# A change to a kernel

A Trainium2 kernel in raw Bass. Each change is traced through the code before it is run; then its result is given, and at the end why.

## The inputs

From the reference program:

~~~python
D_MODEL = 1024
BATCH = 1
SEQ = 256
DEPTH = 2
N_A_LAYERS = DEPTH // 2
N_B_LAYERS = DEPTH - N_A_LAYERS
A_HEADS = 8
A_DK = 128
A_DV = 128
A_KEY_W = A_HEADS * A_DK
A_VAL_W = A_HEADS * A_DV
A_CONV_CH = 2 * A_KEY_W + A_VAL_W
A_IN_W = A_CONV_CH + A_VAL_W + 2 * A_HEADS
CONV_W = 4
CHUNK = 64
B_HEADS = 8
B_DH = 128
B_W = B_HEADS * B_DH
MOBA_BLOCK = 256
MOBA_TOPK = 3
Q_SUB = 32
N_BUCKETS = 32
MAX_DIST = 2048
EPS = 1e-6
N_MIXERS = 2
RET_HEADS = 4
RET_QK_DIM = D_MODEL // RET_HEADS
RET_V_DIM = 2 * D_MODEL // RET_HEADS
RET_QK_WIDTH = RET_HEADS * RET_QK_DIM
RET_WIDTH = RET_HEADS * RET_V_DIM
ROPE_BASE = 10000.0
ATT_HEADS = 16
ATT_HEAD_DIM = 2 * D_MODEL // ATT_HEADS
ATT_WIDTH = ATT_HEADS * ATT_HEAD_DIM
LEFT_CHUNKS = 8
BAND = (LEFT_CHUNKS + 1) * CHUNK
MAX_REL = 2 * CHUNK
N_RET_LAYERS = (DEPTH + 1) // 2
N_ATT_LAYERS = DEPTH // 2
_drawn_inputs = setup_inputs
def setup_inputs(seed=0):
    out = dict(first_inputs(seed))
    for name, value in second_inputs(seed + 1).items():
        if name != "x":
            out[name + "_2"] = value
    return out
def setup_inputs(seed=0):
    import zlib
    import numpy as np
    out = dict(_drawn_inputs(seed))
    spreads = {}
    factors = {'a_norm_g': 4.999,
     'a_out_norm_g': 8.0,
     'kv_norm_g': 8.0,
     'b_norm_g': 8.0,
     'rel_bias': 2.736,
     'final_norm_g': 4.723,
     'att_q_g_2': 7.877,
     'att_k_g_2': 7.725}
    for name, (base, spread) in spreads.items():
        noise = np.random.default_rng([zlib.crc32(name.encode()), seed]).standard_normal(out[name].shape)
        drawn = base * np.exp(spread * noise) if base else spread * noise
        out[name] = jnp.asarray(drawn.astype(out[name].dtype))
    for name, factor in factors.items():
        out[name] = (out[name] * factor).astype(out[name].dtype)
    return out
~~~

## The kernel

This version passes the check below. Parts that the changes do not touch are left out, as marked.

~~~python
import numpy as np
import concourse.bass as bass
from concourse import mybir
from contextlib import ExitStack
P = 128
S = 256
D = 1024
KT = D // P
HEADS = 8
DH = 128
EPS = 1e-6
F32 = mybir.dt.float32
# ... lines 13 to 19 left out
COLS = {}
# ... lines 21 to 24 left out
    COLS[_name] = _at
    _at += _n
N_COLS = _at
C_IDENT, C_CAUSAL, C_STRICT, C_ONEHOT, N_CONST = 0, 128, 256, 384, 640
LEVELS = 7
N_CHUNKS = 112
RAW = 3
UNITS = 4
# ... lines 33 to 42 left out
def two_blocks(nc, x_in, wts, ada_w, cols_in, const_in, lmask_in, w_ab, rel_b, rel_d, dtab, pos, out,
               scr_b, scr_d):
    ctx = ExitStack()
    with ctx:
        def sb(name, shape, dt=F32):
            return ctx.enter_context(nc.sbuf_tensor(name, shape, dt))
        def sem(name):
            return ctx.enter_context(nc.semaphore(name))
        raw = sb("raw", [P, RAW, KT, 256])
        whi = sb("whi", [P, UNITS, 4, 256], F32R)
        wlo = sb("wlo", [P, UNITS, 4, 256], F32R)
        hhi = sb("hhi", [P, KT, S], F32R)
        hlo = sb("hlo", [P, KT, S], F32R)
# ... lines 56 to 59 left out
        cols = sb("columns", [P, N_COLS])
        cst = sb("cst", [P, N_CONST])
        ones = sb("ones", [P, P])
        epsc = sb("epsc", [P, 2])
# ... lines 64 to 67 left out
        ident = cst[:, C_IDENT:C_IDENT + P]
        causal = cst[:, C_CAUSAL:C_CAUSAL + P]
        strict = cst[:, C_STRICT:C_STRICT + P]
# ... lines 71 to 81 left out
        qh, kh, zt = A(0, 8, S), A(2048, 8, S), A(4096, 8, S)
        vb = A(6144, 16, P)
        kdec, kbe = A(8192, 8, P), A(9216, 8, P)
        qkd = A(10240, 16, P)
        nt = A(12288, 16, P)
        tt = A(14336, 16, P)
        uu = A(16384, 16, P)
        hf_a, xsq_a = A(10240, 8, S), A(12288, 8, S)
        pre = A(14336, 6, 259)
        sq_a, rs_a = A(16384, 4, S), A(13312, 4, S)
        vsil = A(17920, 2, S)
        raw_a = A(12288, 4, S)
        st1, vn0, vn1, wt_ = A(12288, 8, P), A(13312, 8, P), A(14336, 8, P), A(2048, 8, P)
        osq, ors, oof = A(15360, 4, S), A(3072, 4, S), A(8192, 2, S)
        pp = ring[:, 0:1, :, :].rearrange("p a b c -> p (a b c)")[:, 0:1024].rearrange("p (a b) -> p a b", a=4)
        ee = ring[:, 1:2, :, :].rearrange("p a b c -> p (a b c)")[:, 0:512].rearrange("p (a b) -> p a b", a=4)
        ke = ring[:, 1:2, :, :].rearrange("p a b c -> p (a b c)")[:, 512:1024].rearrange("p (a b) -> p a b", a=4)
        r16 = sb("r16", [16, 2, S])
        rt16 = A(9216, 4, S, parts=16)
# ... lines 101 to 103 left out
        hc = sb("hc", [P, 5, 16])
# ... lines 105 to 122 left out
        sq4 = A(2048, 4, S)
        zs_c = A(6144, 8, S)
        fb = sb("fb", [16, 512])
        rcol = sb("rcol", [16, 1])
        ps = [ctx.enter_context(nc.psum_tensor(f"ps{i}", [P, 512], F32)) for i in range(8)]
        pj = [ps[0], ps[1]]
# ... lines 129 to 134 stand in the diff
        ab_in_sem = sem("ab_in")
        rel_in_sem = sem("rel_in")
        rel_d_in_sem = sem("rel_d_in")
        lmask_in_sem = sem("lmask_in")
        pos_in_sem = sem("pos_in")
        dtab_in_sem = sem("dtab_in")
        ones_ok_sem = sem("ones_ok")
        w_units_sem = sem("w_units")
        hi_ok_sem = sem("hi_ok")
        lo_ok_sem = sem("lo_ok")
        sq_ok_sem = sem("sq_ok")
        ss_ok_sem = sem("ss_ok")
        ss_read_sem = sem("ss_read")
# ... lines 148 to 151 left out
        dve_own_sem = sem("dve_own")
        ab_ok_sem = sem("ab_ok")
        rows_ok_sem = sem("rows_ok")
        scan_ok_sem = sem("scan_ok")
        rowsT_ok_sem = sem("rowsT_ok")
        bcol_ok_sem = sem("bcol_ok")
        conv_ok_sem = sem("conv_ok")
        qk_raw_sem = sem("qk_raw")
        qk_sq_sem = sem("qk_sq")
        qk_ok_sem = sem("qk_ok")
        vsil_ok_sem = sem("vsil_ok")
        vT_ok_sem = sem("vT_ok")
# ... lines 164 to 168 left out
        nt_ok_sem = sem("nt_ok")
        kT_ok_sem = sem("kT_ok")
        kcol_ok_sem = sem("kcol_ok")
# ... lines 172 to 187 left out
        egb_sem = sem("egb")
# ... lines 189 to 196 left out
        mask_ok_sem = sem("mask_ok")
# ... lines 198 to 205 left out
        pT_ok_sem = sem("pT_ok")
        pT_v_sem = sem("pT_v")
        fin_rope_sem = sem("fin_rope")
        rope_ok_sem = sem("rope_ok")
        sd_ok_sem = sem("sd_ok")
        out_ok_sem = sem("out_ok")
# ... lines 212 to 217 stand in the diff
        bank_free = [sem(f"bank_free{i}") for i in range(2)]
        block = ctx.enter_context(nc.Block())
        @block.sync
        def _(sp):
            sp.dma_start(x[:, 0:4, :], x_in[:, 0:4, :]).then_inc(x_in_sem, 16)
            sp.dma_start(x[:, 4:8, :], x_in[:, 4:8, :]).then_inc(x_in_sem, 16)
            sp.dma_start(cols[:, :], cols_in).then_inc(cols_in_sem, 16)
            for c in range(N_CHUNKS):
                if c >= RAW:
                    sp.wait_ge(lo_ok_sem, max(2 * (c - RAW) + 2, 0))
                sp.dma_start(raw[:, c % RAW, :, :].rearrange("p a b -> p (a b)"), wts[c]).then_inc(raw_in[c % RAW], 16)
                if c == 0:
                    sp.dma_start(cst[:, :], const_in).then_inc(const_in_sem, 16)
# ... lines 231 to 244 left out
            for b in range(2):
                sp.wait_ge(bank_free[b], N_JOBS // 2)
# ... lines 247 to 249 left out
        def _(pool):
            pool.memset(ones[:, :], 1.0).then_inc(ones_ok_sem, 1)
            pool.memset(epsc[:, 0:1], EPS).then_inc(ones_ok_sem, 1)
            pool.memset(epsc[:, 1:2], 1.0).then_inc(ones_ok_sem, 1)
            pool.memset(pre[:, :, 0:3], 0.0).then_inc(ones_ok_sem, 1)
            pool.memset(fb[0:8, 256:512], NEG).then_inc(ones_ok_sem, 1)
            pool.memset(rt16[:, 3, :], 1.0).then_inc(ones_ok_sem, 1)
            pool.wait_ge(lmask_in_sem, 16)
# ... lines 258 to 263 stand in the diff
                pool.tensor_tensor(b, b, sil[:, :].unsqueeze(2).to_broadcast([P, KT, P]), ALU.mult).then_inc(ada_step_sem, 1)
                pool.wait_ge(ada_step_sem, 3 * u + 1)
                pool.tensor_tensor(b[:, 0:4, :], b[:, 0:4, :], b[:, 4:8, :], ALU.add).then_inc(ada_step_sem, 1)
                pool.wait_ge(ada_step_sem, 3 * u + 2)
                pool.tensor_tensor(b[:, 0:2, :], b[:, 0:2, :], b[:, 2:4, :], ALU.add).then_inc(ada_step_sem, 1)
                pool.wait_ge(ada_step_sem, 3 * u + 3)
                if u >= 6:
                    pool.wait_ge(ada_used_sem, u - 5)
                pool.tensor_tensor(ada_sum[:, u % 6, :], b[:, 0, :], b[:, 1, :], ALU.add).then_inc(ada_mul_sem, 1)
            pool.wait_ge(bias_sb_sem, 1)
            pool.dma_start(scr_b.rearrange("p h t -> h p t"), fb[0:8, :].unsqueeze(1).to_broadcast([8, P, 512])).then_inc(scr_out_sem, 16)
# ... lines 275 to 285 left out
            pool.tensor_scalar(fb[:, 0:127], fb[:, 127:254], 0.0, fb[:, 127:128], ALU.mult, ALU.add).then_inc(boot_sem, 1)
            pool.tensor_scalar(fb[:, 384:512], fb[:, 255:383], 0.0, fb[:, 383:384], ALU.mult, ALU.add).then_inc(boot_sem, 1)
            pool.wait_ge(boot_sem, 2)
            pool.dma_start(scr_d.rearrange("p h t -> h p t"), fb[:, :].unsqueeze(1).to_broadcast([16, P, 512])).then_inc(scr_out_sem, 16)
# ... lines 290 to 294 left out
            for h0 in range(0, 16, 8):
                pool.dma_start(bias_d[:, h0:h0 + 8, 0:256], bass.AP(scr_d.tensor, 127 + 512 * h0, [[16 * 512 - 1, P], [512, 8], [1, 256]])).then_inc(bias_ok_sem, 16)
                pool.dma_start(bias_d[:, h0:h0 + 8, 256:384], bass.AP(scr_d.tensor, 255 + 512 * h0, [[16 * 512 - 1, P], [512, 8], [1, 128]])).then_inc(bias_ok_sem, 16)
# ... lines 298 to 301 left out
        def _(pe):
            own_ss = [0]
            def mm(o, l, r, start, stop, skip=True):
                return pe.matmul(o, l, r, start=start, stop=stop, skip_group_check=skip)
            def job(J, form, hi, lo, ready=None):
                bank = v2(pj[J % 2])
                pe.wait_ge(bank_free[J % 2], J // 2)
                cs = chunks_of(J)
                for n, c in enumerate(cs):
                    for half in range(2):
                        unit = 2 * c + half
                        pe.wait_ge(lo_ok_sem, unit + 1)
                        for kk in range(4):
                            k = 4 * half + kk
                            kx = 8 * n + k
                            if ready is not None and k % 2 == 0 and n == 0:
                                pe.wait_ge(h_ok_sem, ready + k // 2 + 1)
                            for t in range(2):
                                w = slice(t * P, t * P + P)
                                for a, (ws, hs) in enumerate(((whi, hi), (whi, lo), (wlo, hi))):
                                    first = n == 0 and k == 0 and t == 0 and a == 0
                                    last = n == len(cs) - 1 and k == KT - 1 and a == 2
                                    if form == "T":
                                        m = mm(bank[:, t, :], ws[:, unit % UNITS, kk, w], hs[:, kx, :], first, last)
                                    else:
                                        m = mm(bank[:, t, :], hs[:, kx, w], ws[:, unit % UNITS, kk, :], first, last)
                        m.then_inc(w_units_sem, 1)
            def sums(src, n, width, cnt_sem, cnt):
                pe.wait_ge(ss_read_sem, own_ss[0])
                for t in range(n):
                    if cnt_sem is not None:
                        pe.wait_ge(cnt_sem, cnt(t))
                    m = mm(ssb[:, 0:width], ones[:, :], src(t), t == 0, t == n - 1)
                m.then_inc(ss_ok_sem, 1)
                own_ss[0] += 1
            def ada(n):
                pe.wait_ge(mod_ok_sem, n)
                for u in range(6 * n, 6 * n + 6):
                    pe.wait_ge(ada_mul_sem, u + 1)
                    mm(ps[7][:, u % 6:u % 6 + 1], ada_sum[:, u % 6, :], ones[:, 0:1], True, True).then_inc(ada_used_sem, 1)
            pe.wait_ge(ones_ok_sem, 6)
            sums(lambda t: xsq_a[:, t, :], 8, S, sq_ok_sem, lambda t: t // 2 + 1)
            pe.wait_ge(const_in_sem, 16)
            def turn_values(i):
                pe.wait_ge(vsil_ok_sem, i + 1)
                pe.wait_ge(vb_ok_sem, i)
# ... lines 348 to 358 stand in the diff
                        m = mm(ps[3][0:16, 0:S], A(6144, 8, 16)[:, k, :], hf_a[:, k, :], k == 0, k == KT - 1)
# ... lines 360 to 401 stand in the diff
                    b = ps[2 + g]
                    if lv:
                        pe.wait_ge(t_ok_sem, max(4 * (lv - 1) + g + 1, 0))
                    for m4 in range(4):
                        blk = 4 * g + m4
# ... lines 407 to 412 stand in the diff
                        pe.wait_ge(u_ok_sem, max(4 * (lv - 1) + g + 1, 0))
                    pe.wait_ge(pe_v_sem, 4 * lv + g + 1)
# ... lines 415 to 420 stand in the diff
                    pe.wait_ge(t_ok_sem, k + 1)
                    pe.wait_ge(u_ok_sem, max(k - 1, 0))
# ... lines 423 to 428 stand in the diff
                    h = 4 * g + n
                    m = mm(ps[2 + g][:, n * P:n * P + P], uu[:, h, :], vb[:, h, :], True, True)
                m.then_inc(un_ok_sem, 1)
            for g in range(2):
                for n in range(4):
                    h = 4 * g + n
                    m = mm(ps[4 + g][:, n * P:n * P + P], kbe[:, h, :], uu[:, 8 + h, :], True, True)
                m.then_inc(wt_ok_sem, 1)
            for g in range(2):
                pe.wait_ge(vn_ok_sem, g + 1)
                for n in range(4):
                    h = 4 * g + n
                    m = mm(ps[6 + g][:, n * P:n * P + P], kdec[:, h, :], vn0[:, h, :], True, True)
# ... lines 442 to 450 left out
            pe.wait_ge(egb_sem, 2)
            for i in range(4):
# ... lines 453 to 461 left out
                sums(lambda t: osq[:, 2 * (i % 2):2 * (i % 2) + 2, :], 1, 512, o_sq_sem, lambda t: i + 1)
# ... lines 463 to 465 left out
            def x_sums(n):
                sums(lambda t: xsq[:, t, :], 8, S, sq_ok_sem, lambda t: 4 * n + t // 2 + 1)
# ... lines 468 to 567 left out
        def _(act):
            ss_n = [0]
            def ln_exp_set():
                act.add_instruction(mybir.InstLoadActFuncSet(name=nc.get_next_instruction_name(), act_func_set_id=6, ins=[], outs=[]))
            def high(c):
                if c >= N_CHUNKS:
                    return
                for half in range(2):
                    unit = 2 * c + half
                    act.wait_ge(raw_in[c % RAW], 16 * (c // RAW + 1))
                    act.wait_ge(w_units_sem, max(unit + 1 - UNITS, 0))
                    act.wait_ge(lo_ok_sem, max(unit + 1 - UNITS, 0))
                    act.activation(whi[:, unit % UNITS, :, :], raw[:, c % RAW, 4 * half:4 * half + 4, :], ACT.Copy).then_inc(hi_ok_sem, 1)
            def at_job(J):
                for c in chunks_of(J):
                    high(c + 1)
                act.wait_ge(w_units_sem, 2 * chunks_of(J)[-1] + 2)
            def bank(J):
                return v2(pj[J % 2])
            def bank_taken(e, J):
                e.wait_ge(bank_free[J % 2], J // 2 + 1)
            def rsqrt(dst, width, scale):
                ss_n[0] += 1
                act.wait_ge(ss_ok_sem, ss_n[0])
                act.activation(dst, ssb[:, 0:width] if len(dst.shape) == 2 else v2(ssb), ACT.Ln, scale=scale, bias=epsc[:, 0:1]).then_inc(ss_read_sem, 1)
                act.wait_ge(ss_read_sem, ss_n[0])
                act.activation(dst, dst, ACT.Exp, scale=-0.5).then_inc(rs_ok_sem, 1)
            def split_h(prep, src, dst):
                for t in range(4):
                    act.wait_ge(hf_ok_sem, 8 * prep + 2 * t + 2)
                    act.activation(dst[:, 2 * t:2 * t + 2, :], src[:, 2 * t:2 * t + 2, :], ACT.Copy).then_inc(hh_ok_sem, 1)
            def square_x(J0):
                for n in range(4):
                    J = J0 + n
                    for c in chunks_of(J):
                        high(c + 1)
# ... lines 604 to 607 left out
                act.activation(xsq_a[:, 2 * t:2 * t + 2, :], x[:, 2 * t:2 * t + 2, :], ACT.Square).then_inc(sq_ok_sem, 1)
            ln_exp_set()
            act.wait_ge(ones_ok_sem, 6)
            rsqrt(rs_a[:, 0, :], S, 1.0 / D)
            high(0)
            split_h(0, hf_a, hhi)
# ... lines 614 to 660 stand in the diff
                    act.activation(pp[:, g, :], ps[2 + g][:, 0:256], ACT.Copy).then_inc(pe_v_sem, 1)
# ... lines 662 to 667 stand in the diff
            for g in range(2):
                act.wait_ge(wt_ok_sem, g + 1)
                act.activation(wt_[:, 4 * g:4 * g + 4, :], v2(ps[4 + g], P), ACT.Copy).then_inc(wv_sem, 1)
            for g in range(2):
                act.wait_ge(vn1_ok_sem, g + 1)
                act.activation(vn1[:, 4 * g:4 * g + 4, :], v2(ps[2 + g], P), ACT.Copy).then_inc(vn1v_sem, 1)
            for i in range(4):
                p2 = slice(2 * (i % 2), 2 * (i % 2) + 2)
                act.wait_ge(o_ok_sem, i + 1)
                act.activation(osq[:, p2, :], v2(ps[4 + i % 2]), ACT.Square).then_inc(o_sq_sem, 1)
                act.wait_ge(o_split_sem, max(i - 1, 0))
                rsqrt(ors[:, p2, :], 512, 1.0 / DH)
            square_x(JOB_OUT_A)
            def attend(J0, pairs, soft0, v0, normed):
# ... lines 682 to 689 left out
                def turned(i):
                    for hh in range(2):
                        act.wait_ge(pT_ok_sem, 2 * (soft0 + i) + hh + 1)
                        act.activation(pt[:, hh, :], ps[5][:, 0:384], ACT.Copy).then_inc(pT_v_sem, 1)
# ... lines 694 to 696 left out
                for i in range(pairs):
# ... lines 698 to 703 left out
                    for k, (raw_, to) in enumerate(((qraw, qn), (kraw, kn))):
                        if k:
                            split_c(J + 1)
                        act.wait_ge(w_units_sem, 2 * chunks_of(J + k)[-1] + 2)
                        if normed:
                            act.activation(sqb[:, 2 * k:2 * k + 2, :], bank(J + k), ACT.Square).then_inc(qk_sq_sem, 1)
# ... lines 710 to 782 left out
        def _(dve):
            steps = [0]
            def own(ins):
                steps[0] += 1
                ins.then_inc(dve_own_sem, 1)
            rs_n = [0]
            def low(c):
                if c >= N_CHUNKS:
                    return
                for half in range(2):
                    unit = 2 * c + half
                    dve.wait_ge(hi_ok_sem, unit + 1)
                    dve.tensor_tensor(wlo[:, unit % UNITS, :, :], raw[:, c % RAW, 4 * half:4 * half + 4, :],
                                      whi[:, unit % UNITS, :, :].bitcast(F32), ALU.subtract).then_inc(lo_ok_sem, 1)
            def lows(J):
                for c in chunks_of(J):
                    low(c + 1)
            def sums_done(J):
                dve.wait_ge(w_units_sem, 2 * chunks_of(J)[-1] + 2)
            def bank(J):
                return v2(pj[J % 2])
            def next_rs():
                rs_n[0] += 1
                dve.wait_ge(rs_ok_sem, rs_n[0])
            def wide(v, n):
                return v.unsqueeze(1).to_broadcast([P, n, v.shape[-1]])
            def prepare(prep, gain, shift, f, rs, hi, lo):
                def lo_part(p):
                    dve.wait_ge(hh_ok_sem, 4 * prep + p + 1)
                    r = slice(2 * p, 2 * p + 2)
                    dve.tensor_tensor(lo[:, r, :], f[:, r, :], hi[:, r, :].bitcast(F32), ALU.subtract).then_inc(h_ok_sem, 1)
                dve.wait_ge(h_ok_sem, 4 * prep)
                for t in range(KT):
                    m = dve.scalar_tensor_tensor(out=f[:, t, :], in0=x[:, t, :], scalar=gain(t), in1=rs, op0=ALU.mult, op1=ALU.mult)
                    if shift is not None:
                        own(m)
                        dve.wait_ge(dve_own_sem, steps[0])
                        m = dve.tensor_scalar(f[:, t, :], f[:, t, :], shift(t), None, ALU.add)
# ... lines 821 to 824 left out
            def split_o(src, tile, n):
                dve.wait_ge(dve_own_sem, steps[0])
                r = slice(tile, tile + n)
                own(dve.tensor_copy(ohi[:, r, :], src))
                dve.wait_ge(dve_own_sem, steps[0])
                return dve.tensor_tensor(olo[:, r, :], src, ohi[:, r, :].bitcast(F32), ALU.subtract)
            dve.wait_ge(cols_in_sem, 16)
            next_rs()
# ... lines 833 to 839 stand in the diff
                    own(dve.tensor_scalar(dst[:, t, :], u[:, 3:259], col("conv", 4 * tile + 3), None, ALU.mult))
                    for j in (2, 1, 0):
                        dve.wait_ge(dve_own_sem, steps[0])
                        m = dve.scalar_tensor_tensor(out=dst[:, t, :], in0=u[:, j:j + S], scalar=col("conv", 4 * tile + j), in1=dst[:, t, :], op0=ALU.mult, op1=ALU.add)
                        if j:
                            own(m)
                    m.then_inc(conv_ok_sem, 1)
            def take_mod(i):
                dve.wait_ge(ada_used_sem, 6 * i + 6)
                a0 = COLS["ada_b"] + 6 * i
                dve.tensor_tensor(mod[:, 6 * i:6 * i + 6], ps[7][:, 0:6], cols[:, a0:a0 + 6], ALU.add).then_inc(mod_ok_sem, 1)
            def take_values(i):
                dve.wait_ge(vT_ok_sem, i + 1)
                for n in range(4):
# ... lines 854 to 869 stand in the diff
                        dve.wait_ge(ab_ok_sem, 1)
                        own(dve.tensor_scalar(rt16[:, 0, :], ps[3][0:16, 0:S], cols[0:16, COLS["rows"]:COLS["rows"] + 1], None, ALU.add))
                        dve.wait_ge(dve_own_sem, steps[0])
# ... lines 873 to 937 stand in the diff
                    dve.copy_predicated(T, lmask[:, lv, :].rearrange("p (a b) -> p a b", b=n), ps[2 + g][:, 256:512].rearrange("p (a b) -> p a b", b=n)).then_inc(t_ok_sem, 1)
            for g in range(2):
                dve.wait_ge(st_ok_sem, g + 1)
                dve.tensor_copy(st1[:, 4 * g:4 * g + 4, :], v2(ps[6 + g], P)).then_inc(stv_sem, 1)
            for i in range(4):
                p2 = slice(2 * (i % 2), 2 * (i % 2) + 2)
                next_rs()
                dve.wait_ge(o_split_sem, i)
                own(dve.scalar_tensor_tensor(out=oof[:, :, :], in0=v2(ps[4 + i % 2]), scalar=col("a_out"), in1=ors[:, p2, :], op0=ALU.mult, op1=ALU.mult))
                dve.wait_ge(dve_own_sem, steps[0])
                own(dve.tensor_tensor(oof[:, :, :], oof[:, :, :], zt[:, 2 * i:2 * i + 2, :], ALU.mult))
                split_o(oof[:, :, :], 2 * i, 2).then_inc(o_split_sem, 1)
            def add_x(J0, gate=None):
                for n in range(4):
# ... lines 952 to 954 left out
                    if gate is None:
                        dve.tensor_tensor(x[:, 2 * n:2 * n + 2, :], bank(J), x[:, 2 * n:2 * n + 2, :], ALU.add).then_inc(bank_free[J % 2], 1)
                    else:
# ... lines 958 to 960 left out
                        m.then_inc(bank_free[J % 2], 1)
            def attend(J0, pairs, soft0, bias, normed, modded):
# ... lines 963 to 973 left out
                def scale_p(i):
                    for hh in range(2):
# ... lines 976 to 978 left out
                        dve.wait_ge(dve_own_sem, steps[0])
# ... lines 980 to 1102 left out
            dve.wait_ge(dve_own_sem, steps[0])
# ... lines 1104 to 1109 left out
def shape_tables():
# ... lines 1111 to 1123 left out
    for lv in range(LEVELS):
# ... lines 1125 to 1134 left out
        dtab[:, h, 256:384] = full[P:, P:]
    inv = (1.0 / (np.float32(10000.0) ** (np.arange(0, 256, 2, dtype=np.float32) / np.float32(256)))).astype(np.float32)
    return cst, lmask.reshape(P, LEVELS * 64), dtab, inv
def laid_out(z):
    def split(w, rows0, cols0):
        return w[rows0:rows0 + D, cols0:cols0 + 256].reshape(KT, P, 256).transpose(1, 0, 2).reshape(P, KT * 256)
# ... lines 1141 to 1148 stand in the diff
        chunks.append(split(z["b_w_in"][0], 0, 256 * i))
        chunks.append(split(z["w_kv"], 0, 256 * i))
        chunks.append(split(z["b_w_in"][0], 0, 1024 + 256 * i))
        chunks.append(split(z["w_kv"], 0, 1024 + 256 * i))
    for n in range(4):
        chunks.append(split(z["b_w_out"][0], 0, 256 * n))
    w = z["ret_w_in_2"][0]
    for h in range(4):
        for c0 in (256 * h, 1024 + 256 * h, 4096 + 512 * h, 4096 + 512 * h + 256, 2048 + 512 * h, 2048 + 512 * h + 256):
            chunks.append(split(w, 0, c0))
# ... lines 1159 to 1175 left out
    rows = np.zeros((P, 2), np.float32)
    rows[0:8, 0] = z["a_dt_bias"][0]
    rows[0:8, 1] = z["a_log"][0]
    conv = z["a_conv_w"][0].reshape(4, 24, P).transpose(2, 1, 0).reshape(P, 96)
    cols = np.concatenate([down(z["a_norm_g"][0]), down(z["kv_norm_g"]), down(z["b_norm_g"][0]), down(z["final_norm_g"]),
# ... lines 1181 to 1211 left out
~~~

## The check

Each version is built for the chip and then run in the instruction-level simulator with its race detector on. The run must end, and the outputs must be finite and agree with the reference within bounds. A version can fail by a data race, a semaphore race, a deadlock, NaN or inf, wrong values, a read of memory that it has not written, or a refusal by the build. The simulator fills memory that was never written with NaN and refuses most reads of bytes that still belong to an earlier tile.

## Change 1, to the kernel above

~~~diff
--- before.py
+++ after.py
@@ -129,6 +129,8 @@
         ssb = ps[2]
         def v2(b, w=S):
             return b[:, :].rearrange("p (a b) -> p a b", b=w)
+        def group_banks(g):
+            return (ps[0], ps[1], ps[7], ps[2]) if g % 2 else (ps[3], ps[4], ps[5], ps[6])
         x_in_sem = sem("x_in")
         cols_in_sem = sem("cols_in")
         const_in_sem = sem("const_in")
@@ -212,6 +214,7 @@
         xn_ok_sem = sem("xn_ok")
         ce_sem = sem("ce")
         boot_sem = sem("boot")
+        tt_ok_sem = sem("tt_ok")
         rowsv_sem = sem("rowsv")
         raw_in = [sem(f"raw_in{i}") for i in range(RAW)]
         ada_in = [sem(f"ada_in{i}") for i in range(2)]
@@ -258,6 +261,9 @@
             for lv in range(LEVELS):
                 pool.tensor_copy(lmask[:, lv, :].rearrange("p (a b) -> p a b", a=4),
                                  mask_in[:, 64 * lv:64 * lv + 64].unsqueeze(1).to_broadcast([P, 4, 64])).then_inc(mask_ok_sem, 1)
+            pool.wait_ge(const_in_sem, 16)
+            pool.wait_ge(conv_ok_sem, 24)
+            pool.tensor_copy(tt[:, :, :], ident.unsqueeze(1).to_broadcast([P, 16, P])).then_inc(tt_ok_sem, 1)
             def ada_unit(u):
                 b = ring[:, u % 2, :, :]
                 pool.wait_ge(ada_in[u % 2], 16 * (u // 2 + 1))
@@ -348,11 +354,21 @@
                 for n in range(4):
                     m = pe.transpose(ps[3][:, n * P:n * P + P], vsil[:, n // 2, (n % 2) * P:(n % 2) * P + P], ident)
                 m.then_inc(vT_ok_sem, 1)
+            def key_sums(i):
+                sums(lambda t: sq_a[:, 2:4, :], 1, 512, qk_sq_sem, lambda t: 2 * i + 2)
             for i in range(4):
-                job(4 * i, "T", hhi, hlo, ready=0 if i == 0 else None)
+                job(3 * i, "T", hhi, hlo, ready=0 if i == 0 else None)
+                if i:
+                    key_sums(i - 1)
+                if i == 1:
+                    pe.wait_ge(scan_ok_sem, 1)
+                    for c in range(2):
+                        for r in range(2):
+                            m = pe.transpose(ps[5][:, c * 32 + 16 * r:c * 32 + 16 * r + 16], r16[:, r, c * P:c * P + P], ident[0:16, 0:16])
+                    m.then_inc(rowsT_ok_sem, 1)
                 if i:
                     turn_values(i - 1)
-                job(4 * i + 1, "T", hhi, hlo)
+                job(3 * i + 1, "T", hhi, hlo)
                 if i == 0:
                     pe.wait_ge(ab_in_sem, 16)
                     for k in range(KT):
@@ -360,42 +376,59 @@
                     m.then_inc(ab_ok_sem, 1)
                     pe.wait_ge(rel_in_sem, 16)
                     mm(ps[4][0:8, 0:S], A(8192, 8, parts=32), onehot, True, True).then_inc(bias_ps_sem, 1)
-                job(4 * i + 2, "T", hhi, hlo)
+                job(3 * i + 2, "T", hhi, hlo)
                 sums(lambda t: sq_a[:, 0:2, :], 1, 512, qk_sq_sem, lambda t: 2 * i + 1)
-                job(4 * i + 3, "T", hhi, hlo)
-                if i == 0:
-                    pe.wait_ge(scan_ok_sem, 1)
-                    for c in range(2):
-                        for r in range(2):
-                            m = pe.transpose(ps[5][:, c * 32 + 16 * r:c * 32 + 16 * r + 16], r16[:, r, c * P:c * P + P], ident[0:16, 0:16])
-                    m.then_inc(rowsT_ok_sem, 1)
-                sums(lambda t: sq_a[:, 2:4, :], 1, 512, qk_sq_sem, lambda t: 2 * i + 2)
+            job(12, "T", hhi, hlo)
+            key_sums(3)
             turn_values(3)
+            z_step = [0]
+            def z_part():
+                s = z_step[0]
+                z_step[0] += 1
+                J, unit, kk = 13 + s // 8, 26 + s // 4, s % 4
+                if s % 8 == 0:
+                    pe.wait_ge(bank_free[J % 2], J // 2)
+                if kk == 0:
+                    pe.wait_ge(lo_ok_sem, unit + 1)
+                k = s % 8
+                for t in range(2):
+                    for a, (ws, hs) in enumerate(((whi, hhi), (whi, hlo), (wlo, hhi))):
+                        m = mm(v2(pj[J % 2])[:, t, :], ws[:, unit % UNITS, kk, t * P:t * P + P], hs[:, k, :],
+                               k == 0 and t == 0 and a == 0, k == KT - 1 and a == 2)
+                if kk == 3:
+                    m.then_inc(w_units_sem, 1)
             pe.wait_ge(qk_ok_sem, 8)
+            def keys_turned(c, b0, b1):
+                for h in range(8):
+                    m = pe.transpose((b0 if h < 4 else b1)[:, (h % 4) * P:(h % 4) * P + P], kh[:, h, c * P:c * P + P], ident)
+                m.then_inc(kT_ok_sem, 1)
+            pe.wait_ge(ss_read_sem, own_ss[0])
+            keys_turned(1, ps[2], ps[7])
             pe.wait_ge(vb_ok_sem, 4)
             groups = [(0, 0), (0, 4), (1, 0), (1, 4)]
             for g, (c, h0) in enumerate(groups):
-                pe.wait_ge(nt_ok_sem, g)
+                if g == 1:
+                    pe.wait_ge(kcol_ok_sem, 1)
+                    pe.wait_ge(bank_free[0], 7)
+                    pe.wait_ge(bank_free[1], 6)
+                if g > 1:
+                    pe.wait_ge(nt_ok_sem, max(g - 1, 0))
                 sc = slice(c * P, c * P + P)
+                gb = group_banks(g)
                 for n in range(4):
                     h = h0 + n
                     o = slice(n * P, n * P + P)
-                    mm(ps[3][:, o], ident[0:16, h:h + 1].to_broadcast([16, P]), r16[:, 0, sc], True, True)
-                    mm(ps[4][:, o], ident[0:16, 8 + h:9 + h].to_broadcast([16, P]), r16[:, 1, sc], True, True)
-                    mm(ps[5][:, o], kh[:, h, sc], kh[:, h, sc], True, True)
-                    m = mm(ps[6][:, o], kh[:, h, sc], qh[:, h, sc], True, True)
+                    mm(gb[0][:, o], ident[0:16, h:h + 1].to_broadcast([16, P]), r16[:, 0, sc], True, True)
+                    mm(gb[1][:, o], ident[0:16, 8 + h:9 + h].to_broadcast([16, P]), r16[:, 1, sc], True, True)
+                    mm(gb[2][:, o], kh[:, h, sc], kh[:, h, sc], True, True)
+                    m = mm(gb[3][:, o], kh[:, h, sc], qh[:, h, sc], True, True)
                 m.then_inc(delta_in_sem, 1)
-            for c in range(2):
-                for h0 in (0, 4):
-                    b = ps[7 if h0 else 2]
-                    pe.wait_ge(kcol_ok_sem, c)
-                    if h0 == 0:
-                        pe.wait_ge(ss_read_sem, own_ss[0])
-                    for n in range(4):
-                        m = pe.transpose(b[:, n * P:n * P + P], kh[:, h0 + n, c * P:c * P + P], ident)
-                m.then_inc(kT_ok_sem, 1)
+            pe.wait_ge(nt_ok_sem, 3)
+            keys_turned(0, ps[5], ps[6])
+            pe.wait_ge(nt_ok_sem, 4)
+            for _ in range(3):
+                z_part()
             pe.wait_ge(kcol_ok_sem, 2)
-            pe.wait_ge(nt_ok_sem, 4)
             for lv in range(LEVELS):
                 n = 1 << lv
                 for g in range(4):
@@ -407,6 +440,7 @@
                         T = tt[:, blk, :].rearrange("p (a two b) -> p a two b", two=2, b=n)[:, :, 0, :]
                         m = mm(b[:, m4 * 64:m4 * 64 + 64], nt[:, blk, :], T if lv else ident.rearrange("p (a two) -> p a two", two=2)[:, :, 0], m4 == 0, True)
                     m.then_inc(p_ok_sem, 1)
+                z_part()
                 for g in range(4):
                     b = ps[2 + g]
                     if lv:
@@ -415,6 +449,7 @@
                     for m4 in range(4):
                         m = mm(b[:, 256 + m4 * 64:256 + m4 * 64 + 64], uu[:, 4 * g + m4, :] if lv else ident, pp[:, g, m4 * 64:m4 * 64 + 64], m4 == 0, True)
                     m.then_inc(tp_ok_sem, 1)
+                z_part()
                 for g in range(4):
                     b = ps[6 + g % 2]
                     k = 4 * lv + g
@@ -423,6 +458,7 @@
                     for m4 in range(4):
                         m = pe.transpose(b[:, m4 * P:m4 * P + P], tt[:, 4 * g + m4, :], ident)
                     m.then_inc(ut_ok_sem, 1)
+                z_part()
             pe.wait_ge(u_ok_sem, 28)
             for g in range(2):
                 for n in range(4):
@@ -614,47 +650,53 @@
             act.wait_ge(cols_in_sem, 16)
             act.activation(sil[:, :], cols[:, COLS["cond"]:COLS["cond"] + KT], ACT.Silu).then_inc(sil_ok_sem, 1)
             for i in range(4):
-                for k in range(4):
-                    J = 4 * i + k
+                for k in range(3):
+                    J = 3 * i + k
                     at_job(J)
-                    if k < 3:
-                        act.wait_ge(conv_ok_sem, max(6 * (i - 1) + 2 * k + 2, 0))
-                        act.activation(pre[:, 2 * k:2 * k + 2, 3:259], bank(J), ACT.Copy).then_inc(bank_free[J % 2], 1)
-                    else:
-                        act.activation(zt[:, 2 * i:2 * i + 2, :], bank(J), ACT.Silu).then_inc(bank_free[J % 2], 1)
-                    if k in (1, 2):
+                    act.wait_ge(conv_ok_sem, max(6 * (i - 1) + 2 * k + 2, 0))
+                    act.activation(pre[:, 2 * k:2 * k + 2, 3:259], bank(J), ACT.Copy).then_inc(bank_free[J % 2], 1)
+                    if k == 0 and i:
+                        rsqrt(rs_a[:, 2:4, :], 512, 1.0)
+                    if k:
                         r = slice(2 * k - 2, 2 * k)
                         act.wait_ge(conv_ok_sem, 6 * i + 2 * k)
                         act.activation(raw_a[:, r, :], raw_a[:, r, :], ACT.Silu).then_inc(qk_raw_sem, 1)
                         act.wait_ge(qk_raw_sem, 2 * i + k)
                         act.activation(sq_a[:, r, :], raw_a[:, r, :], ACT.Square).then_inc(qk_sq_sem, 1)
-                    if k == 2 and i == 0:
-                        ln_exp_set()
-                        act.wait_ge(rows_ok_sem, 1)
-                        act.activation(rt16[:, 1, :], rt16[:, 1, :], ACT.Exp, scale=-1.0).then_inc(rowsv_sem, 1)
-                        act.activation(rcol[:, :], cols[0:16, COLS["rows"] + 1:COLS["rows"] + 2], ACT.Exp)
-                        act.wait_ge(rowsv_sem, 1)
-                        act.activation(rt16[:, 1, :], rt16[:, 1, :], ACT.Ln, bias=epsc[0:16, 1:2]).then_inc(rowsv_sem, 1)
-                        act.wait_ge(rows_ok_sem, 2)
-                        act.activation(r16[:, 1, :], r16[:, 1, :], ACT.Exp).then_inc(scan_ok_sem, 1)
-                    if k == 3:
-                        act.wait_ge(conv_ok_sem, 6 * i + 6)
-                        act.activation(vsil[:, :, :], vsil[:, :, :], ACT.Silu).then_inc(vsil_ok_sem, 1)
-                        ln_exp_set()
-                        rsqrt(rs_a[:, 0:2, :], 512, 1.0)
-                        rsqrt(rs_a[:, 2:4, :], 512, 1.0)
+                if i == 0:
+                    ln_exp_set()
+                    act.wait_ge(rows_ok_sem, 1)
+                    act.activation(rt16[:, 1, :], rt16[:, 1, :], ACT.Exp, scale=-1.0).then_inc(rowsv_sem, 1)
+                    act.activation(rcol[:, :], cols[0:16, COLS["rows"] + 1:COLS["rows"] + 2], ACT.Exp)
+                    act.wait_ge(rowsv_sem, 1)
+                    act.activation(rt16[:, 1, :], rt16[:, 1, :], ACT.Ln, bias=epsc[0:16, 1:2]).then_inc(rowsv_sem, 1)
+                    act.wait_ge(rows_ok_sem, 2)
+                    act.activation(r16[:, 1, :], r16[:, 1, :], ACT.Exp).then_inc(scan_ok_sem, 1)
+                act.wait_ge(conv_ok_sem, 6 * i + 6)
+                act.activation(vsil[:, :, :], vsil[:, :, :], ACT.Silu).then_inc(vsil_ok_sem, 1)
+                ln_exp_set()
+                rsqrt(rs_a[:, 0:2, :], 512, 1.0)
+            at_job(12)
+            rsqrt(rs_a[:, 2:4, :], 512, 1.0)
             act.wait_ge(rowsT_ok_sem, 1)
             act.wait_ge(bcol_ok_sem, 1)
             act.activation(hc[:, 2, 8:16], hc[:, 0, 8:16], ACT.Exp).then_inc(ce_sem, 1)
+            act.activation(zt[:, 0:2, :], bank(12), ACT.Silu).then_inc(bank_free[0], 1)
+            ln_exp_set()
             for g in range(4):
                 act.wait_ge(e_pre_sem, g + 1)
                 act.activation(ee[:, :, :], ee[:, :, :], ACT.Exp).then_inc(e_ok_sem, 1)
                 if g >= 2:
                     act.wait_ge(nt_ok_sem, g)
-                    act.activation(pp[:, 0:2, :], v2(ps[3]), ACT.Exp).then_inc(egb_sem, 1)
+                    act.activation(pp[:, 0:2, :], v2(group_banks(g)[0]), ACT.Exp).then_inc(egb_sem, 1)
                 if g == 1:
                     act.wait_ge(gl_ok_sem, 1)
                     act.activation(hc[:, 2, 0:8], hc[:, 3, 0:8], ACT.Exp).then_inc(ce_sem, 1)
+            high(14)
+            def gate_z(J):
+                i = J - 12
+                act.wait_ge(w_units_sem, 2 * J + 2)
+                act.activation(zt[:, 2 * i:2 * i + 2, :], bank(J), ACT.Silu).then_inc(bank_free[J % 2], 1)
             for lv in range(LEVELS):
                 for g in range(4):
                     act.wait_ge(p_ok_sem, 4 * lv + g + 1)
@@ -662,6 +704,11 @@
                 for g in range(4):
                     act.wait_ge(ut_ok_sem, 4 * lv + g + 1)
                     act.activation(uu[:, 4 * g:4 * g + 4, :], v2(ps[6 + g % 2], P), ACT.Copy).then_inc(u_ok_sem, 1)
+                if lv in (1, 4):
+                    high(15 + lv // 4)
+                    gate_z(13 + lv // 4)
+            gate_z(15)
+            ln_exp_set()
             for g in range(2):
                 act.wait_ge(un_ok_sem, g + 1)
                 act.activation(vn0[:, 4 * g:4 * g + 4, :], v2(ps[2 + g], P), ACT.Copy).then_inc(vn_ok_sem, 1)
@@ -833,7 +880,7 @@
             low(0)
             prepare(0, lambda t: col("a_norm", t), None, hf_a, rs_a[:, 0, :], hhi, hlo)
             def conv(i, k, dst):
-                dve.wait_ge(qk_ok_sem, 2 * i)
+                dve.wait_ge(qk_ok_sem, max(2 * i - 1 if k == 0 else 2 * i, 0))
                 for t in range(2):
                     tile = 8 * k + 2 * i + t
                     u = pre[:, 2 * k + t, :]
@@ -854,16 +901,28 @@
                     h, c = 2 * i + n // 2, n % 2
                     m = dve.tensor_scalar(vb[:, 8 * c + h, :], ps[3][:, n * P:n * P + P], hc[:, 1, 8 * c + h:8 * c + h + 1], None, ALU.mult)
                 m.then_inc(vb_ok_sem, 1)
+            def l2_normalised(i, n):
+                to, sc = ((qh, DH ** -0.5), (kh, 1.0))[n]
+                next_rs()
+                dve.scalar_tensor_tensor(out=to[:, 2 * i:2 * i + 2, :], in0=raw_a[:, 2 * n:2 * n + 2, :], scalar=sc, in1=rs_a[:, 2 * n:2 * n + 2, :], op0=ALU.mult, op1=ALU.mult).then_inc(qk_ok_sem, 1)
             dve.wait_ge(ones_ok_sem, 6)
             for i in range(4):
-                for k in range(4):
-                    J = 4 * i + k
+                for k in range(3):
+                    J = 3 * i + k
                     lows(J)
-                    if k < 3:
-                        dve.wait_ge(bank_free[J % 2], J // 2 + 1)
-                        if k == 2:
-                            dve.wait_ge(vT_ok_sem, i)
-                        conv(i, k, raw_a[:, 2 * k:2 * k + 2, :] if k < 2 else vsil)
+                    dve.wait_ge(bank_free[J % 2], J // 2 + 1)
+                    if k == 2:
+                        dve.wait_ge(vT_ok_sem, i)
+                    conv(i, k, raw_a[:, 2 * k:2 * k + 2, :] if k < 2 else vsil)
+                    if k == 0 and i:
+                        l2_normalised(i - 1, 1)
+                    if k == 1 and i == 1:
+                        dve.wait_ge(rowsT_ok_sem, 1)
+                        for c in range(2):
+                            dve.tensor_copy(hc[:, 0, 8 * c:8 * c + 8], ps[5][:, 32 * c:32 * c + 8])
+                            m = dve.tensor_copy(hc[:, 1, 8 * c:8 * c + 8], ps[5][:, 32 * c + 24:32 * c + 32])
+                        m.then_inc(bcol_ok_sem, 1)
+                        dve.wait_ge(bcol_ok_sem, 1)
                     if k == 1 and i:
                         take_values(i - 1)
                     if k == 1 and i == 0:
@@ -873,65 +932,63 @@
                         dve.scalar_tensor_tensor(out=rt16[:, 1, :], in0=rt16[:, 0, :], scalar=-1.0, in1=rt16[:, 0, :], op0=ALU.mult, op1=ALU.max).then_inc(rows_ok_sem, 1)
                         dve.wait_ge(bias_ps_sem, 1)
                         dve.tensor_copy(fb[0:8, 0:S], ps[4][0:8, 0:S]).then_inc(bias_sb_sem, 1)
-                    if k == 2 and i == 0:
-                        dve.wait_ge(rowsv_sem, 2)
-                        own(dve.scalar_tensor_tensor(out=rt16[:, 2, :], in0=rt16[:, 0, :], scalar=0.0, in1=rt16[:, 1, :], op0=ALU.max, op1=ALU.add))
-                        dve.wait_ge(dve_own_sem, steps[0])
-                        dve.tensor_tensor(r16[:, 1, :], rt16[:, 0, :], rt16[:, 2, :], ALU.subtract)
-                        own(dve.tensor_scalar(rt16[:, 1, :], rt16[:, 2, :], rcol[:, 0:1], -1.0, ALU.mult, ALU.mult))
-                        dve.wait_ge(dve_own_sem, steps[0])
-                        for c in range(2):
-                            cs = slice(c * P, c * P + P)
-                            m = dve.tensor_tensor_scan(r16[:, 0, cs], rt16[:, 3, cs], rt16[:, 1, cs], 0.0, ALU.mult, ALU.add)
-                        m.then_inc(rows_ok_sem, 1)
-                    if k == 3:
-                        if i == 0:
-                            dve.wait_ge(rowsT_ok_sem, 1)
-                            for c in range(2):
-                                dve.tensor_copy(hc[:, 0, 8 * c:8 * c + 8], ps[5][:, 32 * c:32 * c + 8])
-                                m = dve.tensor_copy(hc[:, 1, 8 * c:8 * c + 8], ps[5][:, 32 * c + 24:32 * c + 32])
-                            m.then_inc(bcol_ok_sem, 1)
-                            dve.wait_ge(bcol_ok_sem, 1)
-                        for n, (to, sc) in enumerate(((qh, DH ** -0.5), (kh, 1.0))):
-                            next_rs()
-                            dve.scalar_tensor_tensor(out=to[:, 2 * i:2 * i + 2, :], in0=raw_a[:, 2 * n:2 * n + 2, :], scalar=sc, in1=rs_a[:, 2 * n:2 * n + 2, :], op0=ALU.mult, op1=ALU.mult).then_inc(qk_ok_sem, 1)
+                if i == 0:
+                    dve.wait_ge(rowsv_sem, 2)
+                    own(dve.scalar_tensor_tensor(out=rt16[:, 2, :], in0=rt16[:, 0, :], scalar=0.0, in1=rt16[:, 1, :], op0=ALU.max, op1=ALU.add))
+                    dve.wait_ge(dve_own_sem, steps[0])
+                    dve.tensor_tensor(r16[:, 1, :], rt16[:, 0, :], rt16[:, 2, :], ALU.subtract)
+                    own(dve.tensor_scalar(rt16[:, 1, :], rt16[:, 2, :], rcol[:, 0:1], -1.0, ALU.mult, ALU.mult))
+                    dve.wait_ge(dve_own_sem, steps[0])
+                    for c in range(2):
+                        cs = slice(c * P, c * P + P)
+                        m = dve.tensor_tensor_scan(r16[:, 0, cs], rt16[:, 3, cs], rt16[:, 1, cs], 0.0, ALU.mult, ALU.add)
+                    m.then_inc(rows_ok_sem, 1)
+                l2_normalised(i, 0)
+            lows(12)
+            l2_normalised(3, 1)
             take_values(3)
+            def keys_by_position(c, to, w, b0, b1):
+                dve.wait_ge(kT_ok_sem, 2 - c)
+                for h in range(8):
+                    m = dve.tensor_scalar(to[:, h, :], (b0 if h < 4 else b1)[:, (h % 4) * P:(h % 4) * P + P], w[:, h:h + 1], None, ALU.mult)
+                m.then_inc(kcol_ok_sem, 1)
+            dve.wait_ge(mask_ok_sem, LEVELS)
+            dve.wait_ge(ce_sem, 1)
+            own(dve.scalar_tensor_tensor(out=hc[:, 4, 8:16], in0=hc[:, 1, 8:16], scalar=-1.0, in1=hc[:, 2, 8:16], op0=ALU.mult, op1=ALU.mult))
+            dve.wait_ge(dve_own_sem, steps[0])
+            keys_by_position(1, kbe, hc[:, 4, 8:16], ps[2], ps[7])
             groups = [(0, 0), (0, 4), (1, 0), (1, 4)]
             for g, (c, h0) in enumerate(groups):
+                gb = group_banks(g)
                 dve.wait_ge(delta_in_sem, g + 1)
                 dve.wait_ge(nt_ok_sem, g)
                 for n in range(4):
                     h = h0 + n
-                    m = dve.scalar_tensor_tensor(out=ee[:, n, :], in0=ps[3][:, n * P:n * P + P], scalar=hc[:, 0, 8 * c + h:8 * c + h + 1], in1=causal, op0=ALU.subtract, op1=ALU.add)
+                    m = dve.scalar_tensor_tensor(out=ee[:, n, :], in0=gb[0][:, n * P:n * P + P], scalar=hc[:, 0, 8 * c + h:8 * c + h + 1], in1=causal, op0=ALU.subtract, op1=ALU.add)
                 m.then_inc(e_pre_sem, 1)
                 b4 = slice(4 * g, 4 * g + 4)
                 if c == 0:
-                    own(dve.tensor_copy(hc[:, 3, h0:h0 + 4], v2(ps[3], P)[:, :, P - 1]))
+                    own(dve.tensor_copy(hc[:, 3, h0:h0 + 4], v2(gb[0], P)[:, :, P - 1]))
                     if g == 1:
                         dve.wait_ge(dve_own_sem, steps[0])
                         dve.tensor_tensor(hc[:, 3, 0:8], hc[:, 3, 0:8], hc[:, 0, 0:8], ALU.subtract).then_inc(gl_ok_sem, 1)
-                own(dve.tensor_tensor(nt[:, b4, :], v2(ps[4], P), wide(strict, 4), ALU.mult))
+                own(dve.tensor_tensor(nt[:, b4, :], v2(gb[1], P), wide(strict, 4), ALU.mult))
                 dve.wait_ge(e_ok_sem, g + 1)
-                own(dve.tensor_tensor(ke[:, :, :], v2(ps[5], P), ee[:, :, :], ALU.mult))
-                own(dve.tensor_tensor(qkd[:, b4, :], v2(ps[6], P), ee[:, :, :], ALU.mult))
+                own(dve.tensor_tensor(ke[:, :, :], v2(gb[2], P), ee[:, :, :], ALU.mult))
+                own(dve.tensor_tensor(qkd[:, b4, :], v2(gb[3], P), ee[:, :, :], ALU.mult))
                 dve.wait_ge(dve_own_sem, steps[0])
                 if c == 1:
                     dve.wait_ge(egb_sem, max(g - 1, 0))
                     dve.tensor_tensor(qh[:, h0:h0 + 4, P:S], qh[:, h0:h0 + 4, P:S], pp[:, 0:2, :].rearrange("p a (b c) -> p (a b) c", b=2), ALU.mult)
                 dve.tensor_tensor(nt[:, b4, :], nt[:, b4, :], ke[:, :, :], ALU.mult).then_inc(nt_ok_sem, 1)
-            dve.wait_ge(mask_ok_sem, LEVELS)
             dve.wait_ge(ce_sem, 2)
-            own(dve.scalar_tensor_tensor(out=hc[:, 4, 8:16], in0=hc[:, 1, 8:16], scalar=-1.0, in1=hc[:, 2, 8:16], op0=ALU.mult, op1=ALU.mult))
-            dve.wait_ge(dve_own_sem, steps[0])
-            for c, (to, w) in enumerate(((kdec, hc[:, 2, 0:8]), (kbe, hc[:, 4, 8:16]))):
-                dve.wait_ge(kT_ok_sem, c + 1)
-                for h in range(8):
-                    m = dve.tensor_scalar(to[:, h, :], ps[2 if h < 4 else 7][:, (h % 4) * P:(h % 4) * P + P], w[:, h:h + 1], None, ALU.mult)
-                m.then_inc(kcol_ok_sem, 1)
-            own(dve.tensor_copy(tt[:, :, :], wide(ident, 16)))
-            dve.wait_ge(dve_own_sem, steps[0])
+            keys_by_position(0, kdec, hc[:, 2, 0:8], ps[5], ps[6])
+            low(14)
+            dve.wait_ge(tt_ok_sem, 1)
             for lv in range(LEVELS):
                 n = 1 << lv
+                if lv in (2, 5):
+                    low(15 + lv // 5)
                 for g in range(4):
                     dve.wait_ge(tp_ok_sem, 4 * lv + g + 1)
                     T = tt[:, 4 * g:4 * g + 4, :].rearrange("p g c -> p (g c)").rearrange("p (a two b) -> p a two b", two=2, b=n)[:, :, 0, :]
@@ -1141,8 +1198,10 @@
     chunks = []
     w = z["a_w_in"][0]
     for i in range(4):
-        for k in range(4):
+        for k in range(3):
             chunks.append(split(w, 0, 1024 * k + 256 * i))
+    for i in range(4):
+        chunks.append(split(w, 0, 3 * 1024 + 256 * i))
     for n in range(4):
         chunks.append(split(z["a_w_out"][0], 0, 256 * n))
     for i in range(4):
~~~

### Trace

1. Hunks in order.
- `group_banks(g)`: odd g uses ps0, ps1, ps7, ps2; even g uses ps3 to ps6. New `tt_ok_sem`.
- Pool: the identity fill of `tt` moves here, behind `conv_ok` 24.
- PE: three jobs per i (J = 3i+k), job 12, `key_sums` delayed, rows transpose moved to i == 1, `z_part` runs jobs 13 to 15 in 24 pieces, `keys_turned` into ps2/ps7 and ps5/ps6, new group waits.
- ACT: loop of three jobs, key `rsqrt` delayed, `zt` from jobs 12 to 15, `high(14..16)`.
- DVE: `conv` wait relaxed for k == 0, `l2_normalised`, `hc` copies at i == 1, `keys_by_position`, `low(14..16)`.
- Host: chunks 0 to 11 are q, k, v per i; 12 to 15 are z.

2. Byte map of `A`, taking the first argument as an element offset. `raw_a` 12288 to 13312, `rs_a` 13312 to 14336, `nt` 12288 to 14336, `pre` 14336 to 15890, `tt` 14336 to 16384, `sq_a` 16384 to 17408, `kbe` 9216 to 10240, `rt16` 9216 to 10240, `zt` 4096 to 6144.

3. Pool fill of `tt` over `pre`. DVE raises `conv_ok` twice per conv, 12 convs, 24 in all; Pool waits for 24. The last ACT write of `pre` precedes that conv through `bank_free`. Both operands are SBUF, legal for GpSimd. DVE waits `tt_ok` 1, and the PE reads of `tt` follow `t_ok`. Does the blocked Pool queue stall anything earlier? `conv_ok` 24 needs only `ones_ok` 6 from Pool in the printed lines. `mask_ok` is raised before the new wait. The ada units behind it serve later layers; their call sites are left out.

4. Order of sums and roots. PE: x, q0, k0 (after job 3), q1, k1, up to q3, then k3 after job 12. ACT: x, q0 at the end of i = 0, k0 at i = 1, k = 0, and so on. DVE `next_rs` follows the same order, and `qk_ok` counts q_i = 2i+1, k_i = 2i+2. The `qk_sq` counts 2i+1 and 2i+2 match the ACT squares.

5. Circular waits at i = 1. PE `key_sums(0)` waits `ss_read` 2, raised by the q0 Ln, which needs `vsil` Silu behind `conv_ok` 6, reachable. Job 3 needs `low(3)`, issued in `lows(2)` before the conv. ACT `at_job(3)` runs `high(4)`, units 8 and 9, needing `w_units` 5 and 6 from job 2. `turn_values(0)` waits `vsil_ok` 1 and `vb_ok` 0. PE then takes job 4; DVE reaches the `hc` copies at k == 1, then `take_values(0)`, which reads `hc[:, 1]` after `bcol_ok` 1. `turn_values(1)` needs `vb_ok` 1, given by then. The chain has no cycle.

6. Reuse of `raw_a`, `sq_a`, `rs_a`. `conv(i, 0)` writes `raw_a[0:2]` after `qk_ok` 2i−1, the q normalisation of i−1. `conv(i, 1)` waits 2i, the k normalisation issued just before. The Square into `sq_a[2:4]` at i follows `rsqrt` k(i−1) on ACT, which waited `ss_ok` for that sum. Does `rsqrt` k_i overwrite `rs_a[2:4]` under the DVE read for k(i−1)? ACT earlier waited `conv_ok` 6i+4, and that conv waited `qk_ok` 2i. For q_i, `conv_ok` 6i+2 follows `qk_ok` 2i−1. Both are ordered.

7. `keys_turned(1, ps[2], ps[7])`. PE waits `qk_ok` 8 and `ss_read` for all nine sums, so ps2 is free; ps7 has no printed earlier user. DVE waits `kT_ok` 2−1 = 1. `kbe` overwrites `rt16`, whose last readers precede `rows_ok` 2, hence `scan_ok`, `rowsT_ok` and the DVE wait on it. `hc[:, 4, 8:16]` needs `ce` 1, the first ACT increment, issued before the group loop. The second `ce` comes at g == 1 and `ce` 2 guards `kdec`.

8. Group banks on PE. g = 0 writes ps3 to ps6 after `vb_ok` 4 (ps3 read done; ps4 and ps5 reads precede through DVE's later waits). g = 1 writes ps0, ps1, ps7, ps2: `kcol_ok` 1 frees ps2 and ps7; even jobs 0 to 12 give `bank_free[0]` 7, odd jobs 1 to 11 give `bank_free[1]` 6. g = 2 waits `nt_ok` 1, g = 3 waits `nt_ok` 2, each freeing its bank set. `nt` overwrites `raw_a`/`rs_a` after `qk_ok` 8 via `delta_in`.

9. ACT `pp` Exp from `group_banks(g)[0]`, g = 2 (ps3) and g = 3 (ps0). It follows `e_pre` g+1, so the matmuls and the DVE `ee` reads of that bank are complete; for c == 1 DVE reads no more of `gb[0]`. It waits `nt_ok` g, covering the previous `pp` read through DVE order only as before the change. `nt_ok` 4 follows `egb` 2, so `z_part` writing ps1 and ps0 after `nt_ok` 4 is clear of all group 3 reads. `keys_turned(0, ps[5], ps[6])` waits `nt_ok` 3, after group 2's `own` reads; the level loop waits `kcol_ok` 2 before touching ps5 and ps6.

10. `z_part` counts. 3 + 7×3 = 24 pieces. s = 0: J 13, unit 26; s = 4: unit 27; s = 8: J 14, unit 28, `bank_free[0]` 7; s = 16: J 15, unit 30, `bank_free[1]` 7, given by `gate_z(13)`; s = 23: unit 31. Level lv runs s = 3+3lv to 5+3lv. Start flags match `job`; levels use only ps2 to ps7, so no other `first_mm` clears ps0 or ps1.

11. Weight supply. `high(13)` comes from `at_job(12)`, `low(13)` from `lows(12)`. `high(14)`: unit 28 needs `w_units` 25, unit 29 needs 26, both from job 12. `low(14)` precedes the levels. `high(15)` after ACT level 1: units 30, 31 need `w_units` 27, 28; s = 3 and s = 7 lie in levels 0 and 1. `gate_z(13)` needs 28. `low(15)` at lv 2; unit 30 is first used at s = 16, level 4. `high(16)` after level 4 needs 29, 30: s = 11 and s = 15, the latter after level 4's first matmuls. `gate_z(14)` needs 30. `low(15 + 5 // 5)` = `low(16)` at DVE lv 5 waits on that, and PE level 4 needs nothing from it. `gate_z(15)` needs 32, s = 23, issued before `u_ok` 28 is awaited. SP loads chunk 16 at `lo_ok` 28. `square_x` then starts with `high(17)`. All resolve.

12. Lifetime of `hhi`, `hlo`, `zt`. `z_part` reads `hhi`/`hlo` until level 6; no printed line writes them before the next `prepare`, and their own `sb` storage is not aliased by `A`. `zt` is read by DVE after `next_rs`, raised by ACT instructions issued after `gate_z(15)`; the `rs_ok` increment follows several ACT waits and the Trainium skill, "PSUM — Partial Sum Buffer", gives ScalarE a strict FIFO queue. `pp`, `ee`, `ke` timing against `ring` is unchanged by the PE and DVE order, while the ada units only move later; the guard for `ring` is left out.

13. Removed waits. `mask_ok` moves earlier, `nt_ok` 4 stays before the levels, and the `own` wait after the old `tt` copy is replaced by `tt_ok`. The Silu calls between `ln_exp_set` points are each followed by a reload or by Copy only, and job 16 finds `bank_free[0]` 8 after `gate_z(14)`.

14. Weighing. No printed line shows an unordered access, a miscount or a cycle. The riskiest new access is group 1 writing ps0, ps1, ps7, ps2, closed by `pe.wait_ge(kcol_ok_sem, 1)` and the two `bank_free` waits; next is the Pool write of `tt` over `pre`, closed by `pool.wait_ge(conv_ok_sem, 24)`. The residual risk is a race on a transitive ordering. The forecast is a pass.

Verdict before the run: it passes the check (chance of passing: 66 in 100).

### Result

The version passed the check.

## Why change 1 passed

A near version deadlocked:

~~~text
DeadlockException: Deadlock detected!
simulate(): machine quiescent with 54 timeline(s) still parked — deadlock:
  core 0 I-1161: parked on SemWait { wait: SyncWait { sync_type: semaphore, id: 112, ant_name: Some("lo_ok"), wait_mode: sem_ge_imm, wait_value: Some(11), wait_reg: None }, receive_overhead_ns: 29 }
  core 0 I-1178: parked on DeviceAcq
~~~

From that version to this one:

~~~diff
--- before.py
+++ after.py
@@ -881,5 +881,5 @@
             prepare(0, lambda t: col("a_norm", t), None, hf_a, rs_a[:, 0, :], hhi, hlo)
             def conv(i, k, dst):
-                dve.wait_ge(qk_ok_sem, 2 * i)
+                dve.wait_ge(qk_ok_sem, max(2 * i - 1 if k == 0 else 2 * i, 0))
                 for t in range(2):
                     tile = 8 * k + 2 * i + t
~~~

The easiest place to break is the wait at the head of `conv`. The change delays the key normalisation: `l2_normalised(i - 1, 1)` is now issued after `conv(i, 0)`, under `if k == 0 and i`. On entry to `conv(i, 0)` the DVE has issued only 2i−1 increments of `qk_ok`.

The near version kept `dve.wait_ge(qk_ok_sem, 2 * i)`. At i = 1, k = 0 the DVE waits for 2 with the count at 1. In the printed lines the second increment stands behind that wait in the DVE's own stream, so the DVE stops for good. The rule comes from the code: a wait that only a later instruction of the same engine can meet never passes.

The message fits. `lows(3)` ran `low(4)`, units 8 and 9, so `lo_ok` ends at 10. I-1161 waits for 11, which is unit 10, due from `low(5)` in `lows(4)`, never reached. I-1161 is likely the PE wait in job 5; ACT's `high` would ask for 11 only at chunk 7, and SP's printed wait asks only even counts, 12 for chunk 8.

The passing line waits `2 * i - 1` for k == 0, the query normalisation that last read `raw_a[:, 0:2, :]`. For k == 1 it keeps `2 * i`, which protects `raw_a[:, 2:4, :]`. A chip run of either version is not run.

The trace in hindsight. Steps 4 and 6 decided it: the `qk_ok` numbering q_i = 2i+1, k_i = 2i+2, and the 2i−1 wait of `conv(i, 0)`. Step 6 treated that wait as a guard on data and did not state that 2i there would block the DVE on itself; step 14 ranked other places as riskier. Step 13 was false in one detail: each Silu of `raw_a` is followed by a Square, not by a reload or a Copy only; no Ln or Exp comes before the next `ln_exp_set()`. Steps 3 and 12 left the ada call sites and the `ring` guard open. Steps 7, 12 and 13 rested on left-out lines: earlier users of ps7, later writers of `hhi`/`hlo`, and the number of job 16. The pass settles these, and the ScalarE ordering of `zt` in step 12, for the simulator only.

To carry over. When a change moves an incrementing instruction later in an engine's stream, recount every wait on that semaphore in the same stream against the increments issued before it, and check that a lowered count still covers the last reader of the buffer being overwritten.
